# A change to a kernel

A Trainium2 kernel in Tile for eight cores. Each change is traced through the code before it is run; then its result is given, and at the end why.

## The inputs

From the reference program:

~~~python
D_MODEL = 1024
BATCH = 1
SEQ = 512
DEPTH = 1
CHUNK = 64
Q_BLOCK = 128
PLE_DIM = 256
EPS = 1e-6
NEG_INF = -1e30
MLA_HEADS = 8
MLA_Q_RANK = 256
MLA_KV_RANK = 128
MLA_NOPE = 64
MLA_ROPE = 32
MLA_QK = MLA_NOPE + MLA_ROPE
MLA_V = 64
ROPE_THETA = 10000.0
DIFF_HEADS = 4
DIFF_QK = 64
DIFF_V = 2 * DIFF_QK
MIX_WIDTH = MLA_HEADS * MLA_V + DIFF_HEADS * DIFF_V
NUM_BUCKETS = 32
MAX_DISTANCE = 1024
D_FF = 2816
CONV_WIDTH = 3
OFF_Q_LAT = 0
OFF_KV_LAT = OFF_Q_LAT + MLA_Q_RANK
OFF_K_ROPE = OFF_KV_LAT + MLA_KV_RANK
OFF_DIFF_Q = OFF_K_ROPE + MLA_ROPE
OFF_DIFF_K = OFF_DIFF_Q + DIFF_HEADS * 2 * DIFF_QK
OFF_DIFF_V = OFF_DIFF_K + DIFF_HEADS * 2 * DIFF_QK
IN_COLS = OFF_DIFF_V + DIFF_HEADS * DIFF_V
kernel_name = 'hybrid_mla_diffattn_convffn_ple'
~~~

The reference program's inputs, by name, type and shape, before any split over the cores:

~~~text
x: bfloat16 [1, 512, 1024]
p: bfloat16 [1, 1, 512, 256]
attn_norm_g: bfloat16 [1, 1024]
w_in: bfloat16 [1, 1024, 1952]
q_lat_norm_g: bfloat16 [1, 256]
w_uq: bfloat16 [1, 256, 768]
kv_lat_norm_g: bfloat16 [1, 128]
w_ukv: bfloat16 [1, 128, 1024]
mla_q_norm_g: bfloat16 [1, 96]
mla_k_norm_g: bfloat16 [1, 96]
diff_q_norm_g: bfloat16 [1, 64]
diff_k_norm_g: bfloat16 [1, 64]
lambda_q1: bfloat16 [1, 64]
lambda_k1: bfloat16 [1, 64]
lambda_q2: bfloat16 [1, 64]
lambda_k2: bfloat16 [1, 64]
diff_out_norm_g: bfloat16 [1, 128]
rel_bias: bfloat16 [32, 4]
w_out: bfloat16 [1, 1024, 1024]
ffn_norm_g: bfloat16 [1, 1024]
w_gate: bfloat16 [1, 1024, 2816]
w_up: bfloat16 [1, 1024, 2816]
conv_w: bfloat16 [1, 3, 2816]
conv_b: bfloat16 [1, 2816]
w_down: bfloat16 [1, 2816, 1024]
ple_norm_g: bfloat16 [1, 1024]
w_ple_gate: bfloat16 [1, 1024, 1024]
w_ple_proj: bfloat16 [1, 256, 1024]
~~~

## The kernel

This version passes the check below.

~~~python
import math
import numpy as np
import concourse.bass as bass
from concourse import mybir
G8 = [list(range(8))]
BF = mybir.dt.bfloat16
F32 = mybir.dt.float32
F16 = mybir.dt.float16
A = mybir.ActivationFunctionType
O = mybir.AluOpType
X = mybir.AxisListType.X
AX = ("core_a", "core_b", "hbm")
PAIR = ("core_a", "core_b")
EPS = 1e-6
SY = mybir.DependencyInfo(mybir.DependencyClass.Sync, mybir.DependencyReason.DATA)
NS = mybir.DependencyInfo(mybir.DependencyClass.NoSync, mybir.DependencyReason.DATA)
NEG = -1e30
LAM_INIT = 0.2
BW = 736
def input_shard_spec():
    return {
        "p": (None, None, AX, None),
        "w_uq": (None, None, PAIR),
        "w_ukv": (None, None, PAIR),
        "rel_bias": (None, PAIR),
        "w_gate": (None, None, AX),
        "w_up": (None, None, AX),
        "conv_w": (None, None, AX),
        "conv_b": (None, AX),
        "w_down": (None, AX, None),
    }
def _bucket(rel):
    nb, me = 16, 8
    n = np.abs(rel)
    nf = np.maximum(n, 1).astype(np.float32)
    large = me + (np.log(nf / np.float32(me)) / np.float32(math.log(1024 / me)) * np.float32(nb - me)).astype(np.int32)
    large = np.minimum(large, nb - 1)
    return (rel > 0).astype(np.int32) * nb + np.where(n < me, n, large)
def _consts():
    ident = np.eye(128, dtype=np.float32)
    anti = ident[::-1].copy()
    i = np.arange(128)
    pair = (i[:, None] % 64 == i[None, :] % 64).astype(np.float32)
    blk = (i[:, None] // 64 == i[None, :] // 64).astype(np.float32)
    mask = np.zeros((128, 256), np.float32)
    for pp in range(128):
        mask[pp, (4 - pp // 32) * 64:] = NEG
    inv = np.float32(10000.0) ** (-np.arange(16, dtype=np.float32) / np.float32(16))
    def cs(pos):
        ang = pos.astype(np.float32)[..., None] * inv
        c, s = np.cos(ang), np.sin(ang)
        return np.concatenate([c, c, -s, s], axis=-1).astype(np.float32)
    kt = cs(np.arange(512).reshape(4, 128).T).reshape(128, 256)
    qt = []
    for par in range(2):
        qpos = np.stack([256 * u + 64 * (i // 32) + 32 * par + i % 32 for u in range(2)], axis=1)
        qt.append(cs(qpos).reshape(128, 128))
    oh = np.zeros((2, 32, BW), np.float32)
    for par in range(2):
        rel = np.arange(BW) - 479 - 32 * par
        ok = np.abs(rel) <= 511
        oh[par, _bucket(np.clip(rel, -511, 511)), np.arange(BW)] = ok
    bf = np.concatenate([anti, blk, mask], axis=1)
    return ident, bf, pair, kt, np.stack(qt), oh
def kernel(tc, ins, outs):
    import contextlib
    import ml_dtypes
    nc = tc.nc
    v, s, g, pe, sp = nc.vector, nc.scalar, nc.gpsimd, nc.tensor, nc.sync
    c_id, c_bf, c_pair, c_kt, c_qt, c_oh = _consts()
    bf16 = ml_dtypes.bfloat16
    c_id = nc.inline_tensor(c_id.astype(bf16), name="c_id")
    c_bf = nc.inline_tensor(c_bf.astype(bf16), name="c_bf")
    c_pair = nc.inline_tensor(c_pair, name="c_pair")
    c_kt = nc.inline_tensor(c_kt, name="c_kt")
    c_qt = nc.inline_tensor(c_qt, name="c_qt")
    c_oh = nc.inline_tensor(c_oh.astype(bf16), name="c_oh")
    s.preload_act_table_set("natural_log_exp_and_others")
    with contextlib.ExitStack() as st:
        W = st.enter_context(tc.sbuf_pool(name="w", bufs=1))
        R2 = st.enter_context(tc.sbuf_pool(name="rot", bufs=3))
        PS = st.enter_context(tc.psum_pool(name="ps", bufs=1))
        def nosync(a, b):
            tc.add_manual_dep(a.ins, b.ins.name, NS, reason="order")
        def T(name, shape, dt=BF, tag=None):
            return W.tile(shape, dt, name=name, tag=tag or name)
        def bank(name, slot, dt=F32):
            return PS.tile([128, 512 if dt == F32 else 1024], dt, name=name, tag="bank%d" % slot)
        def warm(n, slot, after=None, N=512):
            w = bank("warm", slot)
            with tc.high_priority(offset=-3000):
                for _ in range(n):
                    m_ = pe.matmul(w[:, 0:N], lhsT=wz[:, 0:128], rhs=wz[:, 0:N], start=True, stop=True)
                    if after is not None:
                        nosync(m_, after)
        x2d = ins["x"][0]
        w_in = ins["w_in"][0].rearrange("(k p) c -> p k c", p=128)
        x_sb = [T("x_sb%d" % t, [128, 1024], tag="A%d" % t) for t in range(4)]
        for t in range(2):
            sp.dma_start(out=x_sb[t][:], in_=x2d[128 * t:128 * t + 128, :])
        vp1 = T("vp1", [8, 128])
        s.dma_start(out=vp1[:], in_=ins["attn_norm_g"][0].rearrange("(k p) -> k p", p=128))
        identt = T("ident", [128, 128])
        s.dma_start(out=identt[:], in_=c_id[:])
        ident = identt[:]
        pid = sp.partition_id()
        par = sp.snap(pid & 1)
        hj = sp.snap((pid >> 1) & 3)
        for t in range(2, 4):
            sp.dma_start(out=x_sb[t][:], in_=x2d[128 * t:128 * t + 128, :])
        def rows(name, n):
            return ins[name][0].rearrange("(k p) -> k p", p=128) if n > 1 else ins[name][0].unsqueeze(0)
        vp2 = T("vp2", [22, 128])
        g.dma_start(out=vp2[0:2, :], in_=rows("q_lat_norm_g", 2))
        g.dma_start(out=vp2[2:3, :], in_=rows("kv_lat_norm_g", 1))
        rb = T("rb", [32, 1])
        g.dma_start(out=rb[:], in_=ins["rel_bias"][:, :])
        g.dma_start(out=vp2[3:4, :], in_=rows("diff_out_norm_g", 1))
        g.dma_start(out=vp2[4:5, :].rearrange("p (h d) -> p h d", h=2), in_=ins["diff_q_norm_g"][0:1, :].unsqueeze(1).to_broadcast([1, 2, 64]))
        g.dma_start(out=vp2[5:6, :].rearrange("p (h d) -> p h d", h=2), in_=ins["diff_k_norm_g"][0:1, :].unsqueeze(1).to_broadcast([1, 2, 64]))
        w_lat = [T("w_lat%d" % h, [128, 4, 416]) for h in range(2)]
        wv = T("wv", [128, 8, 128])
        wk = T("wk", [128, 8, 128])
        wq = T("wq", [128, 8, 128])
        for h in range(2):
            sp.dma_start(out=w_lat[h][:], in_=w_in[:, 4 * h:4 * h + 4, 0:416])
        sp.dma_start(out=vp2[6:14, :], in_=rows("ffn_norm_g", 8))
        sp.dma_start(out=vp2[14:22, :], in_=rows("ple_norm_g", 8))
        cw = T("cw", [4, 352])
        sp.dma_start(out=cw[0:3, :], in_=ins["conv_w"][0])
        sp.dma_start(out=cw[3:4, :], in_=ins["conv_b"][0:1, :])
        ohs = T("ohs", [32, BW])
        sp.dma_start(out=ohs[:], in_=c_oh[bass.ds(par, 1)].rearrange("a b c -> (a b) c"))
        w_ukv = T("w_ukv", [128, 256])
        w_uq = T("w_uq", [128, 2, 192])
        sp.dma_start(out=wv[:], in_=w_in[:, :, bass.ds(hj * 128 + 1440, 128)])
        sp.dma_start(out=w_ukv[:], in_=ins["w_ukv"][0])
        sp.dma_start(out=w_uq[:], in_=ins["w_uq"][0].rearrange("(k p) c -> p k c", p=128))
        sp.dma_start(out=wk[:], in_=w_in[:, :, bass.ds(hj * 128 + 928, 128)])
        ktab = T("ktab", [128, 256], F32)
        sp.dma_start(out=ktab[:], in_=c_kt[:])
        qtab = T("qtab", [128, 128], F32)
        sp.dma_start(out=qtab[:], in_=c_qt[bass.ds(par, 1)].rearrange("a p c -> (a p) c"))
        gq = T("gq", [128, 96])
        gk = T("gk", [128, 96])
        g.dma_start(out=gq[:], in_=ins["mla_q_norm_g"][0].partition_broadcast(128))
        g.dma_start(out=gk[:], in_=ins["mla_k_norm_g"][0].partition_broadcast(128))
        sp.dma_start(out=wq[:], in_=w_in[:, :, bass.ds(hj * 128 + 416, 128)])
        lv = T("lv", [128, 4, 64])
        for i, nm_ in enumerate(("lambda_q1", "lambda_k1", "lambda_q2", "lambda_k2")):
            sp.dma_start(out=lv[:, i, :], in_=ins[nm_][0].partition_broadcast(128))
        cb = T("cb", [128, 512])
        sp.dma_start(out=cb[:], in_=c_bf[:])
        anti, blk, maskr = cb[:, 0:128], cb[:, 128:256], cb[:, 256:512]
        wz = T("wz", [128, 512])
        v.memset(wz[:], 0.0)
        epsb = T("epsb", [128, 1], F32)
        v.memset(epsb[:], EPS)
        scb = T("scb", [128, 2], F32)
        v.memset(scb[:, 0:1], -0.5 * math.log(96.0))
        v.memset(scb[:, 1:2], -0.5 * math.log(64.0))
        ones = T("ones", [128, 2])
        v.memset(ones[:, 0:1], 1.0)
        v.memset(ones[:, 1:2], 0.5)
        qdT = T("qdT", [128, 256])
        mhalf = T("mhalf", [128, 1], F32)
        g.memset(mhalf[:], -0.5)
        onef = T("onef", [1, 1], F32)
        v.memset(onef[:], 1.0)
        id16t = T("id16", [128, 128], F16)
        v.tensor_copy(id16t[:], ident)
        id16 = id16t[:]
        def vecs(name, src, n, slot, dt=F32, after=None):
            ps = bank(name + "p", slot, BF)
            tr = pe.transpose(ps[:, 0:n], src, ident[0:n, 0:n])
            o = T(name, [128, n], dt)
            cp = v.tensor_copy(o[:], ps[:, 0:n])
            if after is not None:
                nosync(tr, after[0])
                nosync(cp, after[1])
            return o
        ssx = T("ssx", [128, 4], F32)
        lnx = T("lnx", [128, 4], F32)
        ax = T("ax", [128, 4], F32)
        xT = [T("xT%d" % u, [128, 8, 256], F16) for u in range(2)]
        xq = [T("xq%d" % u, [128, 8, 128], F16) for u in range(2)]
        gpar = g.partition_id()
        parg = g.snap(gpar & 1)
        vpar = v.partition_id()
        parv = v.snap(vpar & 1)
        xps, xns = [None] * 4, [None] * 4
        ET = mybir.EngineType
        region = tc.manual_schedule(engines={ET.PE, ET.DVE, ET.Activation})
        region.__enter__()
        def sumsq(t):
            sl = slice(t, t + 1)
            junk = R2.tile([128, 1024], BF, name="junk", tag="junk", bufs=1)
            s.activation(junk[:], x_sb[t][:], A.Square, accum_out=ssx[:, sl])
            s.activation(lnx[:, sl], ssx[:, sl], A.Ln, bias=epsb[:], scale=1.0 / 1024)
            s.activation(ax[:, sl], lnx[:, sl], A.Exp, scale=-0.5)
        def norm(t):
            xns[t] = R2.tile([128, 1024], F16, name="xn", tag="xn", bufs=2)
            v.tensor_scalar(xns[t][:], x_sb[t][:], ax[:, t:t + 1], None, O.mult)
        def tr(t):
            xps[t] = [bank("xps", t, F16), bank("xps", (0, 0, 7, 0)[t], F16)] if t >= 2 else [bank("xps", t, F16)]
            for k in range(8):
                o = xps[t][k // 4 if t >= 2 else 0]
                c = k % 4 if t >= 2 else k
                pe.transpose(o[:, 128 * c:128 * c + 128], xns[t][:, 128 * k:128 * k + 128], id16)
        def dummy(n, N=512):
            for _ in range(n):
                pe.matmul(wbank[:, 0:N], lhsT=wz[:, 0:128], rhs=wz[:, 0:N], start=True, stop=True)
        def evac_d(t, nk):
            v.tensor_tensor(xT[t // 2][:, 0:nk, 128 * (t % 2):128 * (t % 2) + 128], xps[t][0][:, 0:128 * nk].rearrange("p (k r) -> p k r", r=128), vc1[:, 0:nk].unsqueeze(2).to_broadcast([128, nk, 128]), O.mult)
        def evac_a(t, nk):
            for k in range(nk, 8):
                s.activation(xT[t // 2][:, k, 128 * (t % 2):128 * (t % 2) + 128], xps[t][1][:, 128 * (k - 4):128 * (k - 4) + 128], A.Copy, scale=vc1[:, k:k + 1])
        def pick(u):
            e, pr = ((g, parg), (v, parv))[u]
            for t in range(2):
                e.tensor_copy(
                    xq[u][:, :, 64 * t:64 * t + 64].rearrange("p k (c i) -> p k c i", i=32),
                    xT[u][:, :, 128 * t:128 * t + 128].rearrange("p k (c i) -> p k c i", i=64)[:, :, :, bass.ds(pr * 32, 32)],
                )
        zk = bank("zk", 4)
        zq = bank("zq", 5)
        def zk_mm(u):
            c = slice(256 * u, 256 * u + 256)
            for k in range(8):
                pe.matmul(zk[:, c], lhsT=w_lat[k // 4][:, k % 4, 256:384], rhs=xT[u][:, k, :], start=(k == 0), stop=(k == 7))
        def zq_mm(u):
            for i in range(2):
                for k in range(8):
                    pe.matmul(zq[:, 256 * i + 128 * u:256 * i + 128 * u + 128], lhsT=w_lat[k // 4][:, k % 4, 128 * i:128 * i + 128], rhs=xq[u][:, k, :], start=(k == 0), stop=(k == 7))
        def rope_mm(u):
            for t in (2 * u, 2 * u + 1):
                for k in range(8):
                    pe.matmul(rps[:, 32 * t:32 * t + 32], lhsT=xT[t // 2][:, k, 128 * (t % 2):128 * (t % 2) + 128], rhs=w_lat[k // 4][:, k % 4, 384:416], start=(k == 0), stop=(k == 7))
        wbank = bank("warm", 6)
        dummy(9)
        vc1 = vecs("vc1", vp1[:], 8, 3)
        sumsq(0)
        norm(0)
        tr(0)
        dummy(1)
        sumsq(1)
        norm(1)
        tr(1)
        dummy(2, 256)
        evac_d(0, 8)
        sumsq(2)
        norm(2)
        tr(2)
        evac_d(1, 8)
        pick(0)
        sumsq(3)
        norm(3)
        tr(3)
        evac_a(2, 4)
        evac_d(2, 4)
        evac_d(3, 4)
        evac_a(3, 4)
        zk_mm(0)
        rps = bank("rps", 1)
        rope_mm(0)
        vps_ = bank("vc2p", 7, BF)
        pe.transpose(vps_[:, 0:22], vp2[:], ident[0:22, 0:22])
        for m in range(3):
            M = 96 if m == 2 else 128
            pe.transpose(vps_[0:M, 24 + 4 * m:28 + 4 * m], cw[:, 128 * m:128 * m + M], ident[0:4, 0:4])
        vc2 = T("vc2", [128, 22], F32)
        v.tensor_copy(vc2[:], vps_[:, 0:22])
        vc3 = vc2[:, 6:22]
        cwc = T("cwc", [128, 12], F32)
        s.activation(cwc[:, 0:8], vps_[:, 24:32], A.Copy)
        s.activation(cwc[0:96, 8:12], vps_[0:96, 32:36], A.Copy)
        pick(1)
        zk_mm(1)
        brow = T("brow", [1, BW])
        for h in range(2):
            bps = bank("bps", 2 + h)
            pe.matmul(bps[0:1, 0:BW // 2], lhsT=rb[:], rhs=ohs[:, h * BW // 2:(h + 1) * BW // 2], start=True, stop=True)
            s.activation(brow[:, h * BW // 2:(h + 1) * BW // 2], bps[0:1, 0:BW // 2], A.Copy)
        bd = nc.dram_tensor("bias_scratch", [1, BW], BF)
        sp.dma_start(out=bd[:, :], in_=brow[:])
        bias = T("bias", [128, 768])
        for u in range(2):
            K = 256 + 256 * u
            for c in range(4):
                sp.dma_start(out=bias[32 * c:32 * c + 32, 256 * u:256 * u + K], in_=bass.AP(bd, 256 * (1 - u) + 64 * c, [[1, 32], [1, K]]))
        w_g = T("w_g", [128, 8, 352])
        w_u = T("w_u", [128, 8, 352])
        for wt, nm_ in ((w_g, "w_gate"), (w_u, "w_up")):
            for h in range(2):
                sp.dma_start(out=wt[:, 4 * h:4 * h + 4, :], in_=ins[nm_][0].rearrange("(k p) c -> p k c", p=128)[:, 4 * h:4 * h + 4, :])
        p_sb = T("p_sb", [64, 256])
        sp.dma_start(out=p_sb[:], in_=ins["p"][0, 0])
        w_pp = T("w_pp", [128, 2, 1024])
        sp.dma_start(out=w_pp[:], in_=ins["w_ple_proj"][0].rearrange("(k p) c -> p k c", p=128))
        w_out = [T("w_out%d" % h, [128, 4, 1024]) for h in range(2)]
        wo = ins["w_out"][0].rearrange("(k p) c -> p k c", p=128)
        for kt in (0, 1, 2, 3, 4, 5, 6, 7):
            sp.dma_start(out=w_out[kt // 4][:, kt % 4, :], in_=wo[:, kt, :])
        xr = T("xr", [128, 512])
        for n in range(2):
            sp.dma_start(out=xr[64 * n:64 * n + 64, :], in_=x2d[bass.ds(pid * 64, 64), 512 * n:512 * n + 512])
        pairM = T("pairM", [128, 128], F32)
        sp.dma_start(out=pairM[:], in_=c_pair[:])
        w_d = T("w_d", [128, 3, 1024])
        for m in range(2):
            sp.dma_start(out=w_d[:, m, :], in_=ins["w_down"][0, 128 * m:128 * m + 128])
        sp.dma_start(out=w_d[0:96, 2, :], in_=ins["w_down"][0, 256:352])
        gqr = T("gqr", [1, 96], F32)
        g.memset(gqr[:], 1.0)
        g.tensor_tensor(gqr[:, 0:64], gq[0:1, 0:64], gk[0:1, 0:64], O.mult)
        kAB = T("kAB", [128, 4, 2, 32], F32)
        qAB = T("qAB", [128, 2, 2, 32], F32)
        for tab, src, gg, n in ((kAB, ktab, gk, 4), (qAB, qtab, gq, 2)):
            sv = src[:].rearrange("p (t a h i) -> p t a h i", a=2, h=2, i=16)
            g.tensor_tensor(tab[:, :, 0, :], src[:].rearrange("p (t a i) -> p t a i", a=2, i=32)[:, :, 0, :], gg[:, 64:96].unsqueeze(1).to_broadcast([128, n, 32]), O.mult)
            for h in range(2):
                g.tensor_tensor(tab[:, :, 1, 16 * h:16 * h + 16], sv[:, :, 1, h, :], gg[:, 80 - 16 * h:96 - 16 * h].unsqueeze(1).to_broadcast([128, n, 16]), O.mult)
        gdqk = T("gdqk", [128, 1], F32)
        g.tensor_tensor(gdqk[:], vc2[:, 4:5], vc2[:, 5:6], O.mult)
        god = T("god", [128, 1], F32)
        g.tensor_scalar(god[:], vc2[:, 3:4], 1.0 - LAM_INIT, None, O.mult)
        lp = T("lp", [128, 2, 64], F32)
        lvv = lv[:].rearrange("p (a b) d -> p a b d", b=2)
        ls = T("ls", [128, 2], F32)
        nlam = T("nlam", [128, 1], F32)
        g.tensor_tensor(lp[:], lvv[:, :, 0, :], lvv[:, :, 1, :], O.mult)
        zq_mm(0)
        zkT = T("zkT", [128, 512], F16)
        v.tensor_scalar(zkT[:], zk[:], vc2[:, 2:3], None, O.mult)
        sqk = T("sqk", [128, 512])
        s.activation(sqk[:], zk[:], A.Square)
        zq_mm(1)
        mps = [bank("mps0", 2), bank("mps1", 3)]
        mkv = [d[:].rearrange("p (t m c) -> p t m c", m=2, c=128) for d in mps]
        msq = T("msq", [128, 8, 64], F32)
        for t in range(4):
            pe.matmul(mps[t // 2][:, 256 * (t % 2):256 * (t % 2) + 256], lhsT=zkT[:, 128 * t:128 * t + 128], rhs=w_ukv[:], start=True, stop=True)
        rope_mm(1)
        ssp = bank("ssp", 0)
        for t in range(4):
            pe.matmul(ssp[:, t:t + 1], lhsT=sqk[:, 128 * t:128 * t + 128], rhs=ones[:, 0:1], start=True, stop=True)
        pe.matmul(ssp[0:96, 8:9], lhsT=gqr[:], rhs=onef[:], start=True, stop=True)
        zqT = T("zqT", [128, 512], F16)
        for i in range(2):
            v.tensor_scalar(zqT[:, 256 * i:256 * i + 256], zq[:, 256 * i:256 * i + 256], vc2[:, i:i + 1], None, O.mult)
        for h in range(2):
            s.activation(msq[:, 4 * h:4 * h + 4, :], mkv[h][:, :, :, 0:64].rearrange("p t m c -> p (t m) c"), A.Square)
        krs = T("krs", [128, 4, 32], F32)
        v.tensor_copy(krs[:], rps[:, 0:128].rearrange("p (t c) -> p t c", c=32))
        krq = T("krq", [128, 4, 32], F32)
        s.activation(krq[:], krs[:], A.Square)
        krA = T("krA", [128, 4, 32], F32)
        krB = T("krB", [128, 4, 32], F32)
        g.tensor_tensor(krA[:], krs[:], kAB[:, :, 0, :], O.mult)
        for h in range(2):
            g.tensor_tensor(krB[:, :, 16 * h:16 * h + 16], krs[:, :, 16 - 16 * h:32 - 16 * h], kAB[:, :, 1, 16 * h:16 * h + 16], O.mult)
        g.tensor_tensor(krA[:], krA[:], krB[:], O.add)
        lnl = T("lnl", [128, 6], F32)
        sl_ = T("sl", [128, 6], F32)
        sl2 = T("sl2", [128, 6], F32)
        s.activation(lnl[:, 0:4], ssp[:, 0:4], A.Ln, bias=epsb[:], scale=1.0 / 128)
        s.activation(sl2[:, 0:4], lnl[:, 0:4], A.Exp, scale=-1.0)
        s.activation(sl_[:, 0:4], lnl[:, 0:4], A.Exp, scale=-0.5)
        mq = bank("mq", 4)
        for u in range(2):
            for i in range(2):
                pe.matmul(mq[:, 192 * u:192 * u + 192], lhsT=zqT[:, 256 * i + 128 * u:256 * i + 128 * u + 128], rhs=w_uq[:, i, :], start=(i == 0), stop=(i == 1))
        kd = bank("kd", 6)
        for u in range(2):
            for k in range(8):
                pe.matmul(kd[:, 256 * u:256 * u + 256], lhsT=wk[:, k, :], rhs=xT[u][:, k, :], start=(k == 0), stop=(k == 7))
        qd = bank("qd", 7)
        def qd_mm(u):
            for k in range(8):
                pe.matmul(qd[:, 128 * u:128 * u + 128], lhsT=wq[:, k, :], rhs=xq[u][:, k, :], start=(k == 0), stop=(k == 7))
        qd_mm(0)
        mss = T("mss", [128, 12], F32)
        mssv = mss[:].rearrange("p (t m) -> p t m", m=2)
        mln = T("mln", [128, 12], F32)
        mrs = T("mrs", [128, 12], F32)
        mrv = mrs[:].rearrange("p (t m) -> p t m", m=2)
        mrl = T("mrl", [128, 6, 2], F32)
        mrlf = mrl[:].rearrange("p t m -> p (t m)")
        krss = T("krss", [128, 4], F32)
        v.tensor_reduce(mss[:, 0:8], msq[:], X, O.add)
        v.tensor_reduce(krss[:], krq[:], X, O.add)
        v.tensor_tensor(mssv[:, 0:4], mssv[:, 0:4], sl2[:, 0:4].unsqueeze(2).to_broadcast([128, 4, 2]), O.mult)
        v.tensor_tensor(mssv[:, 0:4], mssv[:, 0:4], krss[:].unsqueeze(2).to_broadcast([128, 4, 2]), O.add)
        s.activation(mln[:, 0:8], mss[:, 0:8], A.Ln, bias=epsb[:], scale=1.0 / 96)
        s.activation(mrs[:, 0:8], mln[:, 0:8], A.Exp, scale=-0.5)
        qraw = mq[:, 0:384].rearrange("p (t d) -> p t d", d=96)
        qmn = T("qmn", [128, 4, 96], F16)
        qrr = T("qrr", [128, 2, 2, 32], F32)
        v.tensor_copy(qrr[:].rearrange("p u m d -> p (u m) d"), qraw[:, :, 64:96])
        s.activation(qmn[:, :, 0:64], qraw[:, :, 0:64], A.Copy)
        qA = T("qA", [128, 2, 2, 32], F32)
        qB = T("qB", [128, 2, 2, 32], F32)
        g.tensor_tensor(qA[:], qrr[:], qAB[:, :, 0, :].unsqueeze(2).to_broadcast([128, 2, 2, 32]), O.mult)
        for h in range(2):
            g.tensor_tensor(qB[:, :, :, 16 * h:16 * h + 16], qrr[:, :, :, 16 - 16 * h:32 - 16 * h], qAB[:, :, 1, 16 * h:16 * h + 16].unsqueeze(2).to_broadcast([128, 2, 2, 16]), O.mult)
        g.tensor_tensor(qmn[:, :, 64:96], qA[:].rearrange("p u m d -> p (u m) d"), qB[:].rearrange("p u m d -> p (u m) d"), O.add)
        v.tensor_tensor(mrl[:, 0:4], mrv[:, 0:4], sl_[:, 0:4].unsqueeze(2).to_broadcast([128, 4, 2]), O.mult)
        kmn = T("kmn", [128, 4, 2, 96], F16)
        v.tensor_tensor(kmn[:, :, :, 64:96], krA[:].unsqueeze(2).to_broadcast([128, 4, 2, 32]), mrv[:, 0:4].unsqueeze(3).to_broadcast([128, 4, 2, 32]), O.mult)
        for h in range(2):
            v.tensor_tensor(kmn[:, 2 * h:2 * h + 2, :, 0:64], mkv[h][:, :, :, 0:64], mrl[:, 2 * h:2 * h + 2, :].unsqueeze(3).to_broadcast([128, 2, 2, 64]), O.mult)
        vm = T("vm", [128, 4, 2, 64])
        for h in range(2):
            v.tensor_tensor(vm[:, 2 * h:2 * h + 2], mkv[h][:, :, :, 64:128], sl_[:, 2 * h:2 * h + 2].unsqueeze(2).unsqueeze(3).to_broadcast([128, 2, 2, 64]), O.mult)
        dsk = T("dsk", [128, 512])
        s.activation(dsk[:], kd[:], A.Square)
        sqq = T("sqq", [128, 512])
        s.activation(sqq[:], zq[:], A.Square)
        mqsq = T("mqsq", [128, 384], F32)
        s.activation(mqsq[:], mq[:, 0:384], A.Square)
        v.tensor_reduce(ls[:], lp[:], X, O.add)
        s.activation(ls[:], ls[:], A.Exp)
        v.tensor_tensor(nlam[:], ls[:, 1:2], ls[:, 0:1], O.subtract)
        v.tensor_scalar(nlam[:], nlam[:], -LAM_INIT, None, O.add)
        gqk = T("gqk", [96, 1], F32)
        v.tensor_copy(gqk[:], ssp[0:96, 8:9])
        dkp = bank("dkp", 1)
        pe.matmul(dkp[:], lhsT=blk, rhs=dsk[:], start=True, stop=True)
        kmT = T("kmT", [96, 2, 512], F16)
        ktp = bank("ktp", 0, F16)
        for t in range(4):
            for m in range(2):
                pe.transpose(ktp[0:96, 512 * m + 128 * t:512 * m + 128 * t + 128], kmn[:, t, m, :], id16)
        qtp = bank("qtp", 4, F16)
        for i in range(4):
            pe.transpose(qtp[0:96, 128 * i:128 * i + 128], qmn[:, i, :], id16)
        qd_mm(1)
        v.tensor_copy(kmT[:], ktp[0:96, :].rearrange("p (m c) -> p m c", m=2))
        qmT = T("qmT", [96, 4, 128], F16)
        v.tensor_scalar(qmT[:].rearrange("p m c -> p (m c)"), qtp[0:96, 0:512], gqk[:], None, O.mult)
        v.tensor_reduce(mss[:, 8:12], mqsq[:].rearrange("p (t d) -> p t d", d=96), X, O.add)
        ssq = bank("ssq", 5)
        for u in range(2):
            for i in range(2):
                pe.matmul(ssq[:, 256 + u:257 + u], lhsT=sqq[:, 256 * i + 128 * u:256 * i + 128 * u + 128], rhs=ones[:, 1:2], start=(i == 0), stop=(i == 1))
        rdk = T("rdk", [128, 512], F32)
        s.activation(rdk[:], dkp[:], A.Ln, bias=epsb[:], scale=1.0 / 64)
        s.activation(lnl[:, 4:6], ssq[:, 256:258], A.Ln, bias=epsb[:], scale=1.0 / 128)
        dsq = T("dsq", [128, 256])
        s.activation(dsq[:], qd[:, 0:256], A.Square)
        s.activation(sl2[:, 4:6], lnl[:, 4:6], A.Exp, scale=-1.0)
        s.activation(sl_[:, 4:6], lnl[:, 4:6], A.Exp, scale=-0.5)
        dqp = ssq
        v.tensor_tensor(mssv[:, 4:6], mssv[:, 4:6], sl2[:, 4:6].unsqueeze(2).to_broadcast([128, 2, 2]), O.mult)
        s.activation(rdk[:], rdk[:], A.Exp, scale=-0.5)
        s.activation(mln[:, 8:12], mss[:, 8:12], A.Ln, bias=epsb[:], scale=1.0 / 96)
        s.activation(mrs[:, 8:12], mln[:, 8:12], A.Exp, scale=-0.5, bias=scb[:, 0:1])
        v.tensor_tensor(mrl[:, 4:6], mrv[:, 4:6], sl_[:, 4:6].unsqueeze(2).to_broadcast([128, 2, 2]), O.mult)
        rdq = T("rdq", [128, 256], F32)
        kdT = T("kdT", [128, 512])
        for u in range(2):
            lo = 512 * u
            g.tensor_tensor(bias[:, lo:lo + 256], bias[:, lo:lo + 256], maskr, O.add)
        for wt in (w_g, w_u):
            for k in range(8):
                g.tensor_scalar(wt[:, k, :], wt[:, k, :], vc3[:, k:k + 1], None, O.mult)
        vd = T("vd", [128, 4, 128])
        sm = T("sm", [128, 8], F32)
        nm = T("nm", [128, 8], F32)
        rc = T("rc", [128, 8], F32)
        steps = [(1, 1, (0,)), (1, 1, (1,)), (0, 1, (0,)), (0, 1, (1,)), (0, 0, (0,)), (0, 0, (1,)), (1, 0, (0, 1))]
        SB, PB, TP, TB = [None] * 7, [None] * 7, [None] * 7, [None] * 7
        def col(f, u, m):
            return 4 * f + 2 * u + m
        def stS(i):
            f, u, ms = steps[i]
            K = 256 + 256 * u
            sps = SB[i] = bank("sps", (3, 4, 5, 6, 3, 4, 5)[i])
            for e, m in enumerate(ms):
                o = sps[:, K * e:K * e + K]
                if f == 0:
                    pe.matmul(o, lhsT=qdT[64 * m:64 * m + 64, 128 * u:128 * u + 128], rhs=kdT[64 * m:64 * m + 64, 0:K], start=True, stop=False)
                    pe.matmul(o, lhsT=anti, rhs=bias[:, 256 * u:256 * u + K], start=False, stop=True)
                else:
                    pe.matmul(o, lhsT=qmT[:, 2 * u + m, :], rhs=kmT[:, m, 0:K], start=True, stop=False)
                    pe.matmul(o[:, K - 256:K], lhsT=anti, rhs=maskr, start=False, stop=True)
        def stM(i):
            f, u, ms = steps[i]
            K = 256 + 256 * u
            c = col(f, u, ms[0])
            n = len(ms)
            v.tensor_reduce(nm[:, c:c + n], SB[i][:, 0:K * n].rearrange("p (e k) -> p e k", e=n), X, O.max, negate=True)
            if f == 1:
                q = 8 + 2 * u + ms[0]
                v.tensor_tensor(nm[:, c:c + n], nm[:, c:c + n], mrlf[:, q:q + n], O.mult)
        def stE(i):
            f, u, ms = steps[i]
            K = 256 + 256 * u
            P = PB[i] = R2.tile([128, 512], F16, name="P", tag="P", bufs=4)
            for e, m in enumerate(ms):
                c = col(f, u, m)
                s.activation(P[:, K * e:K * e + K], SB[i][:, K * e:K * e + K], A.Exp, bias=nm[:, c:c + 1], scale=(mrlf[:, 8 + 2 * u + m:9 + 2 * u + m] if f == 1 else 1.0), accum_out=sm[:, c:c + 1])
        def width(i):
            f, u, ms = steps[i]
            return (256 + 256 * u) * len(ms)
        def stT(i):
            TP[i] = bank("tp", i % 2, F16)
            for b in range(width(i) // 128):
                pe.transpose(TP[i][:, 128 * b:128 * b + 128], PB[i][:, 128 * b:128 * b + 128], id16)
        def stC(i, eng=0):
            TB[i] = R2.tile([128, 512], F16, name="PT", tag="PT", bufs=4)
            w = width(i)
            if eng == 0:
                v.tensor_copy(TB[i][:, 0:w], TP[i][:, 0:w])
            else:
                s.activation(TB[i][:, 0:w], TP[i][:, 0:w], A.Copy)
        def stO(i):
            f, u, ms = steps[i]
            nb = 2 + 2 * u
            for e, m in enumerate(ms):
                for b in range(nb):
                    lh = TB[i][:, 128 * (nb * e + b):128 * (nb * e + b) + 128]
                    if f == 0:
                        pe.matmul(oD[:, 256 * u + 128 * m:256 * u + 128 * m + 128], lhsT=lh, rhs=vd[:, b, :], start=(b == 0), stop=(b == nb - 1))
                    else:
                        pe.matmul(oM[:, 128 * u + 64 * m:128 * u + 64 * m + 64], lhsT=lh, rhs=vm[:, b, m, :], start=(b == 0), stop=(b == nb - 1))
        vps = bank("vps", 2)
        def v_mm(t):
            for k in range(8):
                pe.matmul(vps[:, 128 * t:128 * t + 128], lhsT=xT[t // 2][:, k, 128 * (t % 2):128 * (t % 2) + 128], rhs=wv[:, k, :], start=(k == 0), stop=(k == 7))
        def rdq_chain():
            pe.matmul(dqp[:, 0:256], lhsT=blk, rhs=dsq[:], start=True, stop=True)
            s.activation(rdq[:], dqp[:, 0:256], A.Ln, bias=epsb[:], scale=1.0 / 64)
            s.activation(rdq[:], rdq[:], A.Exp, scale=-0.5, bias=scb[:, 1:2])
        stS(0)
        rdq_chain()
        stS(1)
        stM(0)
        v.tensor_tensor(kdT[:], kd[:], rdk[:], O.mult)
        stE(0)
        v_mm(0)
        v_mm(1)
        v.scalar_tensor_tensor(qdT[:], qd[:, 0:256], gdqk[:], rdq[:], O.mult, O.mult)
        stM(1)
        stE(1)
        stS(2)
        stS(3)
        stM(2)
        stE(2)
        v_mm(2)
        stT(0)
        v_mm(3)
        stM(3)
        stE(3)
        stC(0)
        s.activation(vd[:], vps[:].rearrange("p (t c) -> p t c", c=128), A.Copy)
        stS(4)
        stT(1)
        stC(1)
        stM(4)
        stE(4)
        oM = bank("oM", 7)
        stO(0)
        stS(5)
        stT(2)
        stM(5)
        stE(5)
        stC(2)
        stS(6)
        stO(1)
        stM(6)
        stE(6)
        stT(3)
        oD = bank("oD", 2)
        stO(2)
        stC(3)
        stT(4)
        stC(4)
        stT(5)
        stO(3)
        stC(5)
        stO(4)
        stO(5)
        v.reciprocal(rc[:, 0:4], sm[:, 0:4])
        rcn = T("rcn", [128, 2], F32)
        v.tensor_scalar(rcn[:], rc[:, 0:4].rearrange("p (u m) -> p u m", m=2)[:, :, 1], nlam[:], None, O.mult)
        stT(6)
        yds = T("yds", [128, 256])
        yms = T("yms", [128, 256])
        od = T("od", [128, 2, 128], F32)
        odn = T("odn", [128, 2, 128])
        ods = T("ods", [128, 128], F32)
        oss = T("oss", [128, 2], F32)
        o1 = T("o1", [128, 2, 128], F32)
        for u in (1, 0):
            s.activation(o1[:, u, :], oD[:, 256 * u + 128:256 * u + 256], A.Copy, scale=rcn[:, u:u + 1])
            v.scalar_tensor_tensor(od[:, u, :], oD[:, 256 * u:256 * u + 128], rc[:, 2 * u:2 * u + 1], o1[:, u, :], O.mult, O.add)
            if u == 1:
                stC(6)
                v.reciprocal(rc[:, 4:8], sm[:, 4:8])
        for u in (1, 0):
            s.activation(ods[:], od[:, u, :], A.Square, accum_out=oss[:, u:u + 1])
        wbank = bank("warm", 4)
        dummy(4, 256)
        stO(6)
        dummy(2, 256)
        omn = T("omn", [128, 256])
        v.tensor_tensor(omn[:].rearrange("p (c d) -> p c d", d=64), oM[:, 0:256].rearrange("p (c d) -> p c d", d=64), rc[:, 4:8].unsqueeze(2).to_broadcast([128, 4, 64]), O.mult)
        s.activation(oss[:], oss[:], A.Ln, bias=epsb[:], scale=1.0 / 128)
        s.activation(oss[:], oss[:], A.Exp, scale=-0.5)
        omp = bank("omp", 6, BF)
        for u in range(2):
            pe.transpose(omp[:, 128 * u:128 * u + 128], omn[:, 128 * u:128 * u + 128], ident)
        for u in range(2):
            v.tensor_scalar(odn[:, u, :], od[:, u, :], oss[:, u:u + 1], None, O.mult)
        s.activation(yms[:], omp[:, 0:256], A.Copy)
        pps = bank("pps", 5, BF)
        for k in range(2):
            pe.transpose(pps[:, 64 * k:64 * k + 64], p_sb[:, 128 * k:128 * k + 128], ident[0:64, 0:64])
        pT = T("pT", [128, 2, 64])
        s.activation(pT[:].rearrange("p k r -> p (k r)"), pps[:, 0:128], A.Copy)
        otp = bank("otp", 3, BF)
        for u in range(2):
            omt = pe.transpose(otp[:, 128 * u:128 * u + 128], odn[:, u, :], ident)
        v.tensor_scalar(yds[:], otp[:, 0:256], god[:], None, O.mult)
        ppj = bank("ppj", 6)
        for k in range(2):
            for n in range(2):
                pe.matmul(ppj[64 * n:64 * n + 64, :], lhsT=pT[:, k, :], rhs=w_pp[:, k, 512 * n:512 * n + 512], start=(k == 0), stop=(k == 1))
        dummy(3, 256)
        pj = T("pj", [128, 512], F32)
        s.activation(pj[:], ppj[:], A.Copy, scale=0.5)
        region.__exit__(None, None, None)
        y2 = T("y2", [128, 2, 8, 32])
        yd, ym = y2[:, 0], y2[:, 1]
        with tc.collective(replica_groups=G8, shared_outs=[y2[:]], sems=2) as cc:
            inc = [cc.remote_dma_broadcast_einops(dst, src[:].rearrange("p (q i) -> p q i", i=32), remote_sem=cc.sems[c], rearrange="R p S f -> S p R f") for c, (dst, src) in enumerate(((ym, yms), (yd, yds)))]
            for c in range(2):
                cc.wait_inc(cc.sems[c], inc[c], acquire=[(ym, yd)[c]])
        x1p = bank("x1p", 2)
        for i, (y, kt, j) in enumerate([(ym, j, j) for j in range(4)] + [(yd, 4 + j, j) for j in range(4)]):
            for n in range(2):
                x1m = pe.matmul(x1p[64 * n:64 * n + 64, :], lhsT=y.rearrange("p r c -> p (r c)")[:, 64 * j:64 * j + 64], rhs=w_out[kt // 4][:, kt % 4, 512 * n:512 * n + 512], start=(i == 0), stop=(i == 7))
        region = tc.manual_schedule(engines={ET.PE, ET.DVE, ET.Activation})
        region.__enter__()
        FP = ((0, 1), (1, 2), (2, 4))
        x1b = [T("x1b%d" % c, [128, 128 * (hi - lo)]) for c, (lo, hi) in enumerate(FP)]
        h1T = [T("h1T%d" % c, [128, hi - lo, 128]) for c, (lo, hi) in enumerate(FP)]
        h1p = [bank("h1p%d" % c, (4, 5, 3)[c], BF) for c in range(3)]
        ss1 = T("ss1", [128, 3], F32)
        sqj = T("sqj", [128, 512], BF)
        for c, (lo, hi) in enumerate(FP):
            v.tensor_tensor(x1b[c][:], x1p[:, 128 * lo:128 * hi], xr[:, 128 * lo:128 * hi], O.add)
        for c, (lo, hi) in enumerate(FP):
            for k in range(hi - lo):
                pe.transpose(h1p[c][:, 128 * k:128 * k + 128], x1b[c][:, 128 * k:128 * k + 128], ident)
            if c == 1:
                s.activation(h1T[c][:].rearrange("p k r -> p (k r)"), h1p[c][:, 0:128 * (hi - lo)], A.Copy)
            else:
                v.tensor_copy(h1T[c][:].rearrange("p k r -> p (k r)"), h1p[c][:, 0:128 * (hi - lo)])
        for c, (lo, hi) in enumerate(FP):
            s.activation(sqj[:, 128 * lo:128 * hi], x1b[c][:], A.Square, accum_out=ss1[:, c:c + 1])
        x1 = T("x1", [128, 512], F32)
        v.tensor_tensor(x1[:], x1p[:], xr[:], O.add)
        ss1t = T("ss1t", [128, 1], F32)
        v.tensor_reduce(ss1t[:], ss1[:], X, O.add)
        pss = bank("pss", 6)
        pe.matmul(pss[:, 0:64], lhsT=ss1t[:].to_broadcast([128, 128]), rhs=pairM[:, 0:64], start=True, stop=True)
        r1s = T("r1s", [128, 64], F32)
        s.activation(r1s[:], pss[:, 0:64], A.Ln, bias=epsb[:], scale=1.0 / 1024)
        s.activation(r1s[:], r1s[:], A.Exp, scale=-0.5)
        s.preload_act_table_set("silu_and_others")
        wbank = bank("warm", 0)
        dummy(6)
        region.__exit__(None, None, None)
        hT = [T("hT%d" % c, [128, 8, hi - lo, 2, 64]) for c, (lo, hi) in enumerate(FP)]
        r1b = T("r1b", [128, 8, 64], F32)
        with tc.collective(replica_groups=G8, shared_outs=[h[:] for h in hT] + [r1b[:]], sems=4) as cc:
            inc = [
                cc.remote_dma_broadcast_einops(hT[c][:].rearrange("p r k n i -> p r (k n i)"), h1T[c][:].rearrange("p k r -> p (k r)"), remote_sem=cc.sems[c], repeat="R p f -> S p R f")
                for c in range(3)
            ]
            inc.append(cc.remote_dma_broadcast_einops(r1b[:], r1s[:], remote_sem=cc.sems[3], repeat="R p f -> S p R f"))
            for c in range(4):
                cc.wait_inc(cc.sems[c], inc[c], acquire=[(hT + [r1b])[c][:]])
        r1bc = r1b[:].rearrange("p r i -> p (r i)")
        Ms = [128, 128, 96]
        kb = [(c, k, n) for c, (lo, hi) in enumerate(FP) for k in range(lo, hi) for n in range(2)]
        def ffn_mm(ps, w, m, c, k, n):
            return pe.matmul(ps[0:Ms[m], :], lhsT=w[:, 4 * n + k, 128 * m:128 * m + Ms[m]], rhs=hT[c][:, :, k - FP[c][0], n, :], start=(c, k, n) == kb[0], stop=(c, k, n) == kb[-1])
        gps = [bank("gps%d" % m, (6, 7, 0)[m]) for m in range(3)]
        g0 = None
        for c in range(3):
            for m in range(3):
                for e in kb:
                    if e[0] == c:
                        gm = ffn_mm(gps[m], w_g, m, *e)
                        g0 = g0 or gm
        w_pg = T("w_pg", [128, 8, 1024])
        for h in range(4):
            d_ = sp.dma_start(out=w_pg[:, 2 * h:2 * h + 2, :], in_=ins["w_ple_gate"][0].rearrange("(k p) c -> p k c", p=128)[:, 2 * h:2 * h + 2, :])
            tc.add_manual_dep(d_.ins, g0.ins.name, SY, reason="after the broadcast")
        ups = [bank("ups%d" % m, 1 + m) for m in range(3)]
        for m in range(3):
            for e in kb:
                ffn_mm(ups[m], w_u, m, *e)
        act = [T("act%d" % m, [128, 512]) for m in range(3)]
        sgs = []
        for m in range(3):
            M = Ms[m]
            gn = T("gn%d" % m, [128, 512], F32, tag="A%d" % m)
            v.tensor_tensor(gn[0:M, :], gps[m][0:M, :], r1bc[0:M, :], O.mult)
            cv = R2.tile([128, 512], F32, name="cv", tag="cv", bufs=3)
            s.activation(cv[0:M, :], gn[0:M, :], A.Identity, scale=cwc[0:M, 4 * m + 2:4 * m + 3], bias=cwc[0:M, 4 * m + 3:4 * m + 4])
            v.scalar_tensor_tensor(cv[0:M, 1:512], gn[0:M, 0:511], cwc[0:M, 4 * m + 1:4 * m + 2], cv[0:M, 1:512], O.mult, O.add)
            v.scalar_tensor_tensor(cv[0:M, 2:512], gn[0:M, 0:510], cwc[0:M, 4 * m:4 * m + 1], cv[0:M, 2:512], O.mult, O.add)
            sg = cv
            s.activation(sg[0:M, :], cv[0:M, :], A.Silu)
            v.tensor_tensor(sg[0:M, :], sg[0:M, :], r1bc[0:M, :], O.mult)
            sgs.append(sg)
        for m in range(3):
            v.tensor_tensor(act[m][0:Ms[m], :], sgs[m][0:Ms[m], :], ups[m][0:Ms[m], :], O.mult)
        DP = ((0, 256), (256, 384), (384, 512))
        ds = [T("ds%d" % c, [128, 8, hi - lo]) for c, (lo, hi) in enumerate(DP)]
        dr = [T("dr%d" % c, [128, 8, hi - lo]) for c, (lo, hi) in enumerate(DP)]
        nd = 0
        for c, (lo, hi) in enumerate(DP):
            w = hi - lo
            per = 512 // w
            for S0 in range(0, 8, per):
                dp = bank("dp", (4, 5, 6, 7, 0)[nd % 5])
                for e in range(per):
                    for m in range(3):
                        for n in range(2):
                            dpm = pe.matmul(dp[64 * n:64 * n + 64, w * e:w * e + w], lhsT=act[m][0:Ms[m], 64 * (S0 + e):64 * (S0 + e) + 64], rhs=w_d[0:Ms[m], m, 512 * n + lo:512 * n + hi], start=(m == 0), stop=(m == 2))
                o = ds[c][:, S0:S0 + per, :].rearrange("p s f -> p (s f)")
                if nd % 2 == 0:
                    v.tensor_copy(o, dp[:])
                else:
                    s.activation(o, dp[:], A.Copy)
                nd += 1
        with tc.collective(replica_groups=G8, shared_outs=[d[:] for d in dr], sems=3) as cc:
            inc = [cc.remote_dma_broadcast_einops(dr[c][:], ds[c][:], remote_sem=cc.sems[c], rearrange="R p S f -> S p R f") for c in range(3)]
            for c in range(3):
                cc.wait_inc(cc.sems[c], inc[c], acquire=[dr[c][:]])
        x2 = [T("x2_%d" % c, [128, hi - lo], F32) for c, (lo, hi) in enumerate(DP)]
        x2b = [T("x2b%d" % c, [128, hi - lo]) for c, (lo, hi) in enumerate(DP)]
        x2ps = []
        h2T = T("h2T", [128, 4, 2, 64])
        ss2 = T("ss2", [128, 3], F32)
        gp = bank("gp", 7)
        ps2 = bank("ps2", 0)
        for c, (lo, hi) in enumerate(DP):
            w = hi - lo
            x2p = bank("x2p", 1 + c)
            x2ps.append(x2p)
            for r in range(8):
                pe.matmul(x2p[:, 0:w], lhsT=ident, rhs=dr[c][:, r, :], start=(r == 0), stop=(r == 7))
            v.tensor_tensor(x2b[c][:], x2p[:, 0:w], x1[:, lo:hi], O.add)
            s.activation(sqj[:, lo:hi], x2b[c][:], A.Square, accum_out=ss2[:, c:c + 1])
            h2p = bank("h2p", (4, 5, 6)[c], BF)
            nk = w // 128
            for k in range(nk):
                pe.transpose(h2p[:, 128 * k:128 * k + 128], x2b[c][:, 128 * k:128 * k + 128], ident)
            pe.matmul(ps2[:, 0:1], lhsT=pairM[:], rhs=ss2[:, c:c + 1], start=(c == 0), stop=(c == 2))
            k0 = lo // 128
            for n in range(2):
                v.tensor_tensor(h2T[:, k0:k0 + nk, n, :], h2p[:, 0:w].rearrange("p (k n r) -> p n k r", n=2, r=64)[:, n], vc3[:, 8 + 4 * n + k0:8 + 4 * n + k0 + nk].unsqueeze(2).to_broadcast([128, nk, 64]), O.mult)
            for k in range(k0, k0 + nk):
                for n_ in range(2):
                    for n in range(2):
                        pe.matmul(gp[64 * n:64 * n + 64, :], lhsT=h2T[:, k, n_, :], rhs=w_pg[:, 4 * n_ + k, 512 * n:512 * n + 512], start=(k == 0 and n_ == 0), stop=(k == 3 and n_ == 1))
        r2 = T("r2", [128, 1], F32)
        v.tensor_scalar(r2[:], ps2[:, 0:1], 4.0 / 1024, 4.0 * EPS, O.mult, O.add)
        g.tensor_tensor(r2[:], r2[:], mhalf[:], O.pow)
        for c, (lo, hi) in enumerate(DP):
            v.tensor_tensor(x2[c][:], x2ps[c][:, 0:hi - lo], x1[:, lo:hi], O.add)
        gt = T("gt", [128, 512], F32)
        OP = ((0, 256), (256, 512))
        fin = [T("fin%d" % c, [128, 8, 256]) for c in range(2)]
        ob = [T("ob%d" % c, [128, 256]) for c in range(2)]
        for c, (lo, hi) in enumerate(DP):
            s.activation(gt[:, lo:hi], gp[:, lo:hi], A.Tanh, scale=r2[:])
            v.scalar_tensor_tensor(gt[:, lo:hi], gt[:, lo:hi], 1.0, pj[:, lo:hi], O.add, O.mult)
            v.tensor_tensor(ob[lo // 256][:, lo % 256:lo % 256 + hi - lo], gt[:, lo:hi], x2[c][:], O.add)
        with tc.collective(replica_groups=G8, shared_outs=[fin[0][:], fin[1][:]], sems=2) as cc:
            inc = [cc.remote_dma_broadcast_einops(fin[c][:], ob[c][:], remote_sem=cc.sems[c], repeat="R p f -> S p R f") for c in range(2)]
            for c in range(2):
                cc.wait_inc(cc.sems[c], inc[c], acquire=[fin[c][:]])
        ov = outs[0][0].rearrange("(r p) (n c f) -> n c p r f", p=64, n=2, c=2)
        for c in range(2):
            for n in range(2):
                (sp if n == 0 else s).dma_start(out=ov[n, c], in_=fin[c][64 * n:64 * n + 64])
~~~

## The check

Each version is built for the chip and then run in the instruction-level simulator with its race detector on. The run must end, and the outputs must be finite and agree with the reference within bounds. A version can fail by a data race, a semaphore race, a deadlock, NaN or inf, wrong values, a read of memory that it has not written, or a refusal by the build. The simulator fills memory that was never written with NaN and refuses most reads of bytes that still belong to an earlier tile. Tile gives a tile its slot at its first write; tiles of one tag take their slots in the order in which the code first writes them, while other ready work may be reordered; a deadlock over slots is found when the kernel is built.

## Change 1, to the kernel above

~~~diff
--- before.py
+++ after.py
@@ -2,6 +2,8 @@
 import numpy as np
 import concourse.bass as bass
 from concourse import mybir
+from concourse.libnrt import PhysicalAddress
+from concourse.replica_groups import get_dma_mask_from_physical, logical_to_physical_core_id
 G8 = [list(range(8))]
 BF = mybir.dt.bfloat16
 F32 = mybir.dt.float32
@@ -460,10 +462,10 @@
         kdT = T("kdT", [128, 512])
         for u in range(2):
             lo = 512 * u
-            g.tensor_tensor(bias[:, lo:lo + 256], bias[:, lo:lo + 256], maskr, O.add)
+            badd = g.tensor_tensor(bias[:, lo:lo + 256], bias[:, lo:lo + 256], maskr, O.add)
         for wt in (w_g, w_u):
             for k in range(8):
-                g.tensor_scalar(wt[:, k, :], wt[:, k, :], vc3[:, k:k + 1], None, O.mult)
+                nosync(g.tensor_scalar(wt[:, k, :], wt[:, k, :], vc3[:, k:k + 1], None, O.mult), badd)
         vd = T("vd", [128, 4, 128])
         sm = T("sm", [128, 8], F32)
         nm = T("nm", [128, 8], F32)
@@ -784,9 +786,17 @@
             v.scalar_tensor_tensor(gt[:, lo:hi], gt[:, lo:hi], 1.0, pj[:, lo:hi], O.add, O.mult)
             v.tensor_tensor(ob[lo // 256][:, lo % 256:lo % 256 + hi - lo], gt[:, lo:hi], x2[c][:], O.add)
         with tc.collective(replica_groups=G8, shared_outs=[fin[0][:], fin[1][:]], sems=2) as cc:
-            inc = [cc.remote_dma_broadcast_einops(fin[c][:], ob[c][:], remote_sem=cc.sems[c], repeat="R p f -> S p R f") for c in range(2)]
-            for c in range(2):
-                cc.wait_inc(cc.sems[c], inc[c], acquire=[fin[c][:]])
+            for arm in tc.SwitchCoreId([ET.Pool], n=128):
+                me = arm.logical % 8
+                base = arm.logical - me
+                root = logical_to_physical_core_id(base, arm.node_id_4)
+                to = PhysicalAddress.from_phys(root, node_id=arm.node_id_4)
+                got = sum(bin(get_dma_mask_from_physical(logical_to_physical_core_id(base + r, arm.node_id_4), root)).count("1") for r in range(8))
+                for c in range(2):
+                    cc.remote_dma(fin[c][:, me, :], ob[c][:], remote_sem=cc.sems[c], pid=to.pnc, routing_id=to.rid, dma_engine_mask=get_dma_mask_from_physical(arm.pa.phys, root))
+                if me == 0:
+                    for c in range(2):
+                        cc.wait_inc(cc.sems[c], got, acquire=[fin[c][:]])
         ov = outs[0][0].rearrange("(r p) (n c f) -> n c p r f", p=64, n=2, c=2)
         for c in range(2):
             for n in range(2):
~~~

### Trace

1. The diff, hunk by hunk.
 - Imports: `PhysicalAddress`, `get_dma_mask_from_physical` and `logical_to_physical_core_id`. No memory is touched.
 - Bias and weight scaling: the `bias` add is kept as `badd`, and each of the 16 `g.tensor_scalar(wt[:, k, :], ...)` instructions gets a NoSync edge to it. Tiles: `bias`, `w_g`, `w_u`; engine: Pool.
 - Last collective: two broadcasts become two `cc.remote_dma` per arm of `tc.SwitchCoreId([ET.Pool], n=128)`. Each sends `ob[c]` [128, 256] to `fin[c][:, me, :]` on one core. `wait_inc` on `cc.sems[0]` and `cc.sems[1]` moves under `if me == 0`, with the value `got` and no `acquire`.

2. Does the NoSync edge close a cycle? `nosync(a, b)` calls `tc.add_manual_dep(a.ins, b.ins.name, NS, ...)`. The passing use `tc.add_manual_dep(d_.ins, g0.ins.name, SY, reason="after the broadcast")` puts the first argument after the second. So each scale follows `badd`, which holds the u = 1 add after the loop: `bias[:, 512:768]`.
 That add needs the eight bias loads and `maskr`. The bias loads need `bd`, which needs `brow`, which comes from `rb` and `ohs` through PE and ScalarE. None of these reads a scaled `w_g` or `w_u`. All 17 instructions are on Pool, and the code already writes them in that order. No cycle forms.

3. Does the NoSync edge take away a data wait? The edge is only added. The scale still reads `wt` after its load and `vc3` after the `vc2` copy, and the FFN matmuls still read the scaled tiles. Tile tracks those by tile access, so the first trip (`w_g`, k = 0), a middle one (`w_g`, k = 7) and the last (`w_u`, k = 7) keep their dependencies. `vc3` is `vc2[:, 6:22]`, so column 7 of it is inside [128, 22]. Legal and closed.

4. Are the shapes and indices of the sends legal? `fin[c]` is [128, 8, 256]. For me = 0 the slice is `fin[c][:, 0, :]`, for me = 3 `[:, 3, :]`, for me = 7 `[:, 7, :]`, each [128, 256]. `ob[c]` is [128, 256] in the same bfloat16 default of `T`, so no cast occurs. The old `repeat="R p f -> S p R f"` put sender R at `fin[:, R, :]`, and `me` now takes that place. The layout read by `ov` (`p r f`, r from 0 to 7) is unchanged for the receiver.

5. Is every byte of `ob` ready? `DP` is (0, 256), (256, 384), (384, 512). c = 0 fills `ob[0][:, 0:256]`, c = 1 fills `ob[1][:, 0:128]`, c = 2 fills `ob[1][:, 128:256]`. Both tiles are complete before a dependent send, and the source side of a send is an ordinary read of the tile.

6. Does the count on the receiver fit? The mask for sender r is `get_dma_mask_from_physical(arm.pa.phys, root)`, and `got` sums the one-bits of the same function over r = 0..7 with the same root. Each `cc.sems[c]` receives one send from each of eight cores, the root's own included. If one increment comes per engine in the mask, core 0 waits for exactly the full sum. The Trainium skill, on DMA semaphores, states that only the full count means that all the data has landed, and that each engine used posts its own strongly ordered increment after its data. Each c has its own semaphore, so increments of c = 1 cannot fill the count of c = 0. How the builder converts a mask into remote increments is not printed, so no fault can be claimed from it.

7. Which core is the receiver in each arm? `base = arm.logical - me`, so logical 0 to 7 give base 0, and the root is logical core 0. For me = 0, `to` is itself; for me = 5 it is still core 0. All sixteen sends (eight senders, two tiles) land in core 0's `fin`. No send has another destination.

8. What do cores 1 to 7 read afterwards? The tail is outside any arm: `(sp if n == 0 else s).dma_start(out=ov[n, c], in_=fin[c][64 * n:64 * n + 64])`. It runs on every core, for c in 0, 1 and n in 0, 1, over all eight r. Take core 3: its Pool arm sends to core 0, skips both waits, and leaves the switch. Its sync and scalar queues then read its own `fin[0]` and `fin[1]`, 8 × 256 elements on 128 partitions of each.
 Who writes those bytes on core 3? Before the change the eight broadcasts did. After it, `fin` is written only as the destination of sends addressed to `to`, which is core 0. Tags `fin0` and `fin1` are used nowhere else, so no other write covers them. The bytes are therefore unwritten on core 3, and likewise on 1, 2, 4, 5, 6 and 7. The one escape would be a check that looks only at core 0's output and lets the others copy undefined bytes; no printed line states that.

9. Does the missing `acquire` leave core 0's read unordered? Before, `acquire=[fin[c][:]]` tied the wait on semaphore c to the later read. Now the wait stands in an arm on Pool, while the reads are issued from SP and ScalarE. `shared_outs=[fin[0][:], fin[1][:]]` still names both tiles on the collective, and Tile schedules a conditional block as one unit. Whether leaving the collective hands `fin` to the reader after the wait is builder behaviour that the lines leave out. A race on core 0 stays possible but is not shown.

10. Is a semaphore left unmatched on the other cores? Cores 1 to 7 neither wait on `cc.sems` nor receive increments, so nothing hangs there. Core 0 receives from all eight cores, since each core takes its arm once. No hang follows.

11. Weighing. The scaling hunk closes, and the gather into core 0 is consistent in slots, bytes and count. The possible fault is core 0's unacquired read. The one that holds on every schedule is step 8: seven cores store from `fin` tiles that nothing writes. It is met at the final output DMA, as a read of never-written memory whose contents would be NaN. The forecast is that failure, with doubt about whether the check looks at those cores.

Verdict before the run: it reads memory that it has not written, or goes out of bounds (chance of passing: 40 in 100).

### Result

The version read memory that it had not written, or went out of bounds.

~~~text
concourse.bass_interp.WorkerFailure: Worker process crashed during simulation: 2 (exit code 1), 4 (exit code 1), 7 (exit code 1), 8 (exit code 1)
Worker 2 raised RuntimeError: Attempt to read data for sbuf tensor fin0_1265 (id: 177) accessed memory that's uninitialized
(The other workers' errors are in this exception's `raised`, and on stderr.)
~~~

## Why change 1 failed

Another version passed the same check. Against the failing version:

~~~diff
--- before.py
+++ after.py
@@ -165,6 +165,9 @@
         v.memset(ones[:, 0:1], 1.0)
         v.memset(ones[:, 1:2], 0.5)
         qdT = T("qdT", [128, 256])
+        fin = [T("fin%d" % c, [128, 8, 256]) for c in range(2)]
+        for f_ in fin:
+            g.memset(f_[:], 0.0)
         mhalf = T("mhalf", [128, 1], F32)
         g.memset(mhalf[:], -0.5)
         onef = T("onef", [1, 1], F32)
@@ -779,7 +782,6 @@
             v.tensor_tensor(x2[c][:], x2ps[c][:, 0:hi - lo], x1[:, lo:hi], O.add)
         gt = T("gt", [128, 512], F32)
         OP = ((0, 256), (256, 512))
-        fin = [T("fin%d" % c, [128, 8, 256]) for c in range(2)]
         ob = [T("ob%d" % c, [128, 256]) for c in range(2)]
         for c, (lo, hi) in enumerate(DP):
             s.activation(gt[:, lo:hi], gp[:, lo:hi], A.Tanh, scale=r2[:])
~~~

Change 1 replaces two broadcasts that wrote every core's `fin[c]` with `cc.remote_dma(fin[c][:, me, :], ob[c][:], ...)`. Its destination `to` comes from `logical_to_physical_core_id(base, ...)`; for logical cores 0 to 7, `base` is 0. All 16 sends (8 cores, 2 tiles) therefore land on one core.

The closing `dma_start(out=ov[n, c], in_=fin[c][64 * n:64 * n + 64])` stands outside the arms and still runs on every core. On the other seven nothing writes `fin`, so the store reads uninitialised bytes; the message names `fin0`, matching the c = 0 read. Which worker is which core is not printed.

The deciding rule, that a read of unwritten memory is refused, comes from the check and the message. In the earlier kernel each core's `fin` was filled by all eight senders, under `acquire=[fin[c][:]]`.

The repair moves `fin` up and adds `g.memset(f_[:], 0.0)`. It gives the bytes a defined value, but not the result: seven cores still gather nothing and store zeros. It silences the check rather than restoring the old outputs. Whether a chip run is harmed is unclear: the seven cores would store stale bytes, and the code does not show whether anyone uses those outputs.

The trace in hindsight. The forecast was right, and by the real cause. Step 8 decided it.

Step 2 is false in "That add needs the eight bias loads": `badd` works on `bias[:, 512:768]`, which only the four u = 1 loads write.

Step 9 is false in "the wait stands in an arm on Pool": `cc.wait_inc` by default executes nothing and holds no engine; it declares a count, and readers wait through `acquire=`. Step 1 is false in "no `acquire`": the diff prints `cc.wait_inc(cc.sems[c], got, acquire=[fin[c][:]])`. The "missing `acquire`" of step 9 and the "unacquired read" of step 11 repeat that error: core 0's stores wait for the count, and the passing version keeps these lines.

Step 10 is false in "neither wait on `cc.sems`": a reader after the join of the arms waits for the largest count over them, and the join pads the other arms up to it. Its conclusion that nothing hangs stands.

Step 8's doubt, a check that looks at core 0 alone, did not save this version: the stores are refused as reads. Steps 6 and 9 rested partly on unprinted builder behaviour.

To carry over. When a broadcast becomes a send to one core, check every later read of the destination that still runs on all cores, and ask what wrote those bytes on the cores that no longer receive.
